# A change to a kernel

A Trainium2 kernel in raw Bass. Each change is traced through the code before it is run; then its result is given, and at the end why.

## The inputs

From the reference program:

~~~python
D_MODEL = 1024
BATCH = 1
SEQ = 512
DEPTH = 2
HEAD_DIM = 64
ROT_DIM = HEAD_DIM // 4
ROPE_THETA = 500000.0
A_GROUPS = ((128, 1), (512, 4), (2048, 16))
A_HEADS = 8
B_HEADS = D_MODEL // (2 * HEAD_DIM)
D_FF = ((8 * D_MODEL // 3 + 255) // 256) * 256
CONV_WIDTH = 3
Q_BLOCK = 128
N_A_LAYERS = DEPTH // 2
N_B_LAYERS = DEPTH - N_A_LAYERS
NORM_EPS = 1e-6
SUBLN_EPS = 1e-5
NEG_INF = -1e30
kernel_name = "yoco_dilated_diffattn_convffn_block"
~~~

The reference program's inputs, by name, type and shape:

~~~text
x: float32 [1, 512, 1024]
c: float32 [1, 1024]
positions: int32 [1, 512]
mod_mix_w: float32 [2, 1024, 3072]
mod_mix_b: float32 [2, 3072]
mod_ffn_w: float32 [2, 1024, 3072]
mod_ffn_b: float32 [2, 3072]
norm_pre_mix: float32 [2, 1024]
norm_post_mix: float32 [2, 1024]
norm_pre_ffn: float32 [2, 1024]
norm_post_ffn: float32 [2, 1024]
ffn_w_gate: float32 [2, 1024, 2816]
ffn_w_up: float32 [2, 1024, 2816]
ffn_conv_w: float32 [2, 3, 2816]
ffn_conv_b: float32 [2, 2816]
ffn_w_down: float32 [2, 2816, 1024]
a_w_qkv: float32 [1, 1024, 4608]
a_w_o: float32 [1, 512, 1024]
kv_norm: float32 [1024]
kv_mod_w: float32 [1024, 2048]
kv_mod_b: float32 [2048]
b_w_k: float32 [1024, 1024]
b_w_v: float32 [1024, 1024]
b_w_q: float32 [1, 1024, 1024]
b_lambda_q1: float32 [1, 64]
b_lambda_k1: float32 [1, 64]
b_lambda_q2: float32 [1, 64]
b_lambda_k2: float32 [1, 64]
b_subln: float32 [1, 128]
b_w_o: float32 [1, 1024, 1024]
~~~

## The kernel

This version passes the check below. Parts that the changes do not touch are left out, as marked.

~~~python
import math
from contextlib import ExitStack
import numpy as np
import concourse.bass as bass
from concourse import mybir
F32 = mybir.dt.float32
F32R = mybir.dt.float32r
BF16 = mybir.dt.bfloat16
I32 = mybir.dt.int32
ALU = mybir.AluOpType
ACT = mybir.ActivationFunctionType
AX = mybir.AxisListType
P = 128
HEAD_DIM = 64
# ... lines 15 to 19 left out
SCORE_SCALE = HEAD_DIM ** -0.5
LAYER_B = 1
LAM_INIT = 0.8 - 0.6 * math.exp(-0.3 * LAYER_B)
CLASSES = 4
# ... lines 24 to 27 left out
        self.stream, self.k, self.step, self.before = stream, k, step, before
class Count:
    def __init__(self, eng):
        self.eng, self.n, self.turn, self.per = eng, {}, None, {}
# ... lines 32 to 36 left out
        per = self.per.get(sig.stream, 0)
        assert per % sig.k == 0 and value > 0, (sig.stream, per, event)
        return sig.sems[event % sig.k], (self.turn * (per // sig.k * sig.step) + value if per else value)
    def done(self, sig, ahead=0):
        return self._number(sig, ahead, 1)
    def here(self, sig, ahead=0):
        event = self.n.get(sig.stream, 0) + ahead
        return sig.sems[event % sig.k], sig.step
    def at(self, stream, k):
        assert self.turn is None or self.per.get(stream, 0) % k == 0, (stream, k)
        return self.n.get(stream, 0) % k
    def passed(self, stream, events=1):
        self.n[stream] = self.n.get(stream, 0) + events
    def loop(self, turns, **per):
        return _Loop(self, turns, per)
class _Loop:
    def __init__(self, count, turns, per):
        self.count, self.turns, self.per = count, turns, per
# ... lines 55 to 58 left out
        c.turn, c.per = self.fori.__enter__(), self.per
# ... lines 60 to 69 left out
        c.turn, c.per = None, {}
        return False
def yoco_trunk(nc, x, c, positions, mod_mix_w, mod_mix_b, mod_ffn_w, mod_ffn_b,
# ... lines 73 to 76 left out
    _, T, D = x.shape
    FF = ffn_w_gate.shape[2]
    DT = D // P
    FT = FF // P
    NT = T // P
    A_INNER = a_w_o.shape[1]
    PAIRS = A_INNER // P
# ... lines 84 to 90 left out
    MIX, FFN, KV = (0, 3 * DT), (6 * DT, 9 * DT), 12 * DT
    NMOD = 14 * DT
    C_ROW, PRE_MIX, POST_MIX, PRE_FFN, POST_FFN, KVN = 0, DT, 3 * DT, 5 * DT, 7 * DT, 9 * DT
    NVEC = 10 * DT
    CONV = 4 * FT
    with ExitStack() as ctx:
        def sb(name, shape, dt=F32, where=ctx):
            return where.enter_context(nc.sbuf_tensor(name, shape, dt))
# ... lines 99 to 103 left out
        macc = sb("macc", [P, DT, P])
        identf = sb("identf", [P, P])
        onesf = sb("onesf", [P, P])
        identb = sb("identb", [P, P], BF16)
        band = sb("band", [P, 7 * P], BF16)
        near = sb("near", [P, 2 * P], BF16)
        causal = sb("causal", [P, T], BF16)
        cosT = sb("cosT", [P, T])
        sinT = sb("sinT", [P, T])
# ... lines 113 to 123 left out
        tmp = sb("tmp", [P, 4, T])
        gb = sb("gb", [P, D])
        nmax = sb("nmax", [P, 2, 2])
        den = sb("den", [P, 4, 2])
        rden = sb("rden", [P, NT, 2])
# ... lines 129 to 132 left out
        Y_SUM, Y_RMS, X_SUM, X_RMS = (stat[:, j * NT:(j + 1) * NT] for j in range(4))
        ffn_mem, l0_mem, l1_mem = ExitStack(), ExitStack(), ExitStack()
        with ffn_mem:
            hhi = sb("hhi", [P, DT, T], F32R, ffn_mem)
            hlo = sb("hlo", [P, DT, T], F32R, ffn_mem)
            ghi = sb("ghi", [P, FT, T], F32R, ffn_mem)
# ... lines 139 to 145 stand in the diff
            prob = sb("prob", [P, 2, 6 * P], F32, l0_mem)
            probT = sb("probT", [P, 2, 6 * P], F32, l0_mem)
# ... lines 148 to 153 stand in the diff
            xn0 = sb("xn0", [P, NT, D], F32, start_mem)
            rows = sb("rows", [P, 4, P], F32, start_mem)
            row1 = sb("row1", [1, 5, P], F32, start_mem)
# ... lines 157 to 159 left out
            ang = sb("ang", [P, 3, T], F32, start_mem)
# ... lines 161 to 170 left out
            qkB1 = sb("qkB1", [P, 2, T], F32, l1_mem)
# ... lines 172 to 191 left out
            return ctx.enter_context(nc.psum_tensor(name, shape, F32))
        ps = pb("ps", [P, 8, T])
        accs, scores, turned, pv_acc = ps[:, 0:3, :], ps[:, 3:5, :], [ps[:, 5, :], ps[:, 6, :]], ps[:, 7, :]
# ... lines 195 to 200 stand in the diff
            return Signal(nc, ctx, name, stream, k, step, before)
        w_landed = signal("w_landed", "chunk", 3, 16)
        hi_ready = signal("hi_ready", "chunk")
        lo_ready = signal("lo_ready", "chunk")
        chunk_used = signal("chunk_used", "chunk")
        acc_free = signal("acc_free", "bank", 3)
        t_ready = signal("t_ready", "tjob")
# ... lines 208 to 214 stand in the diff
        pv_ready = signal("pv_ready", "unit")
        o_out = signal("o_out", "unit", before=1)
        o_square = signal("o_square", "unit1")
        o_var = signal("o_var", "unit1")
# ... lines 219 to 224 stand in the diff
        y_done = signal("y_done", "ydone")
        y_summed = signal("y_summed", "tok")
        y_rms = signal("y_rms", "tok")
# ... lines 228 to 238 left out
        h_ready = signal("h_ready", "h")
# ... lines 240 to 244 left out
        s_chain = signal("s_chain", "schain")
# ... lines 246 to 251 left out
        masks_ready = signal("masks_ready", "masks_ready")
# ... lines 253 to 262 left out
        sines_ready = signal("sines_ready", "sines_ready")
# ... lines 264 to 266 left out
        x_scaled = signal("x_scaled", "x_scaled")
        m_known = signal("m_known", "m_known")
# ... lines 269 to 275 stand in the diff
            return slice(j * P, (j + 1) * P)
        def by_class(ap):
            return ap.rearrange("p (i c) -> p c i", c=CLASSES)
        def classed(ap):
            return ap.rearrange("p (c i) -> p c i", c=CLASSES)
        def score_mask0(cls):
            return band[:, (3 - cls) * P:(3 - cls) * P + T]
        block = ctx.enter_context(nc.Block())
        @block.sync
        def _(sp):
            at = Count(sp)
            def load(src, cols=P):
                sp.wait_ge(*at.done(lo_ready, -3))
                k = src.shape[1]
                dst = raw[:, at.at("chunk", 3), 0:k * cols].rearrange("p (k n) -> p k n", n=cols)
# ... lines 291 to 300 left out
            for dst, src in ((PRE_MIX, norm_pre_mix), (POST_MIX, norm_post_mix), (PRE_FFN, norm_pre_ffn), (POST_FFN, norm_post_ffn)):
                sp.dma_start(rows[dst:dst + 2 * DT, 0, :], src.rearrange("l (r n) -> (l r) n", n=P)).then_inc(*at.here(vec_landed))
            sp.dma_start(rows[KVN:KVN + DT, 0, :], kv_norm.rearrange("(r n) -> r n", n=P)).then_inc(*at.here(vec_landed))
            sp.dma_start(x_tok[:], x[0].rearrange("(t p) d -> p t d", p=P)).then_inc(*at.here(x_landed))
            for j in range(DT):
                sp.dma_start(mstart[:, j], columns(mod_mix_w[0], 2 * P * j, 2 * P)).then_inc(mods_landed[j].sems[0], 16)
            def load_pair(start):
# ... lines 308 to 315 stand in the diff
                    load(columns(ffn_w_gate[layer], ft * P))
                    load(columns(ffn_w_up[layer], ft * P))
                for ft in range(FT):
# ... lines 319 to 338 left out
        def _(pe):
            at = Count(pe)
            def product(out_, w, rhs_hi, rhs_lo, first, last):
                slot, cols = w
                pe.matmul(out_, whi[:, slot, cols], rhs_hi, start=first, stop=False)
                pe.matmul(out_, whi[:, slot, cols], rhs_lo, start=False, stop=False)
                return pe.matmul(out_, wlo[:, slot, cols], rhs_hi, start=False, stop=last)
            def project(rhs, k0, k1, ksteps=DT, first=True, last=True, stride=P, col0=0, done=True, open_=True):
                bank = acc[at.at("bank", 3)]
                slot = at.at("chunk", 3)
                if open_:
                    if first:
                        pe.wait_ge(*at.done(acc_free, -3))
                    pe.wait_ge(*at.done(lo_ready))
                for k in range(k0, k1):
                    mm = product(bank[:], (slot, slice(k * stride + col0, k * stride + col0 + P)), rhs[0](k), rhs[1](k),
                                 first and k == 0, last and k == ksteps - 1)
                if done:
                    mm.then_inc(*at.here(chunk_used))
                    at.passed("chunk")
                    if last:
                        at.passed("bank")
            def keep_warm(n, bank=None):
                for _ in range(n):
                    pe.matmul((pv_acc if bank is None else bank), identb[:], causal[:], start=True, stop=True)
# ... lines 364 to 381 left out
            def tiles(hi, lo, base=0):
                return (lambda k: hi[:, base + k, :]), (lambda k: lo[:, base + k, :])
# ... lines 384 to 389 left out
            def turn_tiles(srcs):
                bank = job()
                for j, s in enumerate(srcs):
                    ins = pe.transpose(bank[:, tile_cols(j)], s, identf[:])
                job_done(ins)
            def mod_columns(n0, n):
                pe.wait_ge(*at.done(m_summed, -1))
                columns_of([macc[:, n0 + j, :] for j in range(n)])
# ... lines 398 to 524 left out
            for j0, j1 in ((0, 3), (3, 5)):
                pe.wait_ge(*at.done(m0_summed, j1 - 1))
                bank = job()
                for j in range(j0, j1):
                    for half in range(2):
                        ins = pe.matmul(bank[:, 2 * (j - j0) + half:2 * (j - j0) + half + 1], macc0[:, 2 * DVE_MODS[j] + half, :],
                                        onesf[:, 0:1], start=True, stop=True)
                job_done(ins)
# ... lines 533 to 603 stand in the diff
                enter((h, h, h), (0, 0, 0))
                for n in range(2 * FT):
                    if n > 2:
                        project(h, 0, DT)
                    ft = n // 2
# ... lines 609 to 683 left out
        def _(act):
            at = Count(act)
            def split_head(ahead=2):
                slot = (at.n.get("chunk", 0) + ahead) % 3
                act.wait_ge(*at.done(w_landed, ahead))
                act.wait_ge(*at.done(chunk_used, ahead - 3))
                act.activation(whi[:, slot, :], raw[:, slot, :], ACT.Copy).then_inc(*at.here(hi_ready, ahead))
            def job_ready():
                act.wait_ge(*at.done(t_ready))
                return turned[at.at("tjob", 2)]
            def job_read(ins):
                ins.then_inc(*at.here(t_free))
                at.passed("tjob")
# ... lines 697 to 787 left out
            for t in range(NT):
                act.activation(junk(0), x_tok[:, t, :], ACT.Square, scale=D ** -0.5,
                               accum_out=X_SUM[:, t:t + 1]).then_inc(*at.here(x_squared))
# ... lines 791 to 793 left out
            for t in range(NT):
                act.activation(xn0[:, t, :], x_tok[:, t, :], ACT.Copy, scale=X_RMS[:, t:t + 1]).then_inc(*at.here(x_scaled))
                at.passed("x_scaled")
            for k in range(DT):
                bank = job_ready()
# ... lines 799 to 805 stand in the diff
            split_head(2)
            at.passed("tjob", 3 + len(PE_MODS) + 3)
            act.wait_ge(*at.done(t_free, -1))
            act.wait_ge(*at.done(m_known))
            for k in range(DT):
                act.activation(hhi[:, k, :], z0[:, k, :], ACT.Identity, scale=presc[:, k:k + 1],
                               bias=modc[:, MIX[0] + k:MIX[0] + k + 1]).then_inc(*at.here(h_hi))
                at.passed("h")
            def read_head_of_o(dst, natural, scale=None):
                bank = job_ready()
                src = classed(bank[:]) if natural is not None else bank[:]
                func = dict(func=ACT.Copy) if scale is None else dict(func=ACT.Copy, scale=scale)
# ... lines 818 to 863 stand in the diff
                    base = layer * CONV
                    act.wait_ge(*at.done(chunk_used))
                    act.activation(tmp[:, 0, :], acc[at.at("bank", 3)], ACT.Identity,
                                   bias=convc[:, base + 3 * FT + ft:base + 3 * FT + ft + 1],
                                   scale=convc[:, base + 2 * FT + ft:base + 2 * FT + ft + 1]).then_inc(*at.here(tap_ready))
                    at.passed("chunk")
                    split_head()
                    act.wait_ge(*at.done(acc_free))
                    act.activation(tmp[:, 1, :], tmp[:, 0, :], ACT.Gelu_apprx_tanh).then_inc(*at.here(gelu_ready))
                    act.wait_ge(*at.done(acc_free, 1))
                    act.activation(ghi[:, ft, :], tmp[:, 2, :], ACT.Copy).then_inc(*at.here(g_hi))
# ... lines 875 to 880 left out
                    if ft in SPREADS:
                        spread_gain(SPREADS.index(ft))
# ... lines 883 to 888 stand in the diff
            act.preload_act_table(ACT.Exp)
            def head_body(attend, proj, back, head):
                units = 0
                def read_v():
                    act.wait_ge(*at.done(chunk_used))
                    act.activation(vB1, acc[at.at("bank", 3)][:], ACT.Copy).then_inc(*at.here(acc_free))
                for s in range(7):
# ... lines 896 to 900 left out
                    if attend and s < 4:
                        n, u = s, s % 2
                        L = (n + 1) * P
# ... lines 904 to 949 left out
        def _(dve):
            at = Count(dve)
            def chain(ins):
                ins.then_inc(*at.here(v_chain))
                dve.wait_ge(*at.done(v_chain))
                at.passed("vchain")
            def split_rest(ahead=2):
                slot = (at.n.get("chunk", 0) + ahead) % 3
                dve.wait_ge(*at.done(hi_ready, ahead))
                head = whi[:, slot, :].bitcast(F32)
                dve.tensor_tensor(wlo[:, slot, :], raw[:, slot, :], head, ALU.subtract).then_inc(*at.here(lo_ready, ahead))
            def job_ready():
                dve.wait_ge(*at.done(t_ready))
                return turned[at.at("tjob", 2)]
            def job_read(ins):
                ins.then_inc(*at.here(t_free))
                at.passed("tjob")
# ... lines 967 to 1047 left out
            def mod_columns(col, n):
                bank = job_ready()
                job_read(dve.tensor_tensor(modc[:, bass.ds(col, n)], bank[:, 0:n], bcol[:, bass.ds(col, n)], ALU.add))
# ... lines 1051 to 1066 left out
            def pre_scale(set_, col, gain):
                chain(dve.scalar_tensor_tensor(presc[:, set_ * DT:(set_ + 1) * DT], modc[:, col + DT:col + 2 * DT], 1.0,
                                               vcol[:, gain:gain + DT], ALU.add, ALU.mult))
            def post_gain(set_, col, gain):
                chain(dve.tensor_tensor(postg[:, set_ * DT:(set_ + 1) * DT], modc[:, col + 2 * DT:col + 3 * DT],
                                        vcol[:, gain:gain + DT], ALU.mult))
# ... lines 1073 to 1149 left out
            for j in PE_MODS:
                ins = dve.tensor_tensor(modc[:, 2 * j:2 * j + 2], modc[:, 2 * j:2 * j + 2], bcol[:, 2 * j:2 * j + 2], ALU.add)
            for chunk in range(3):
                split_rest(chunk)
            for pairs in (DVE_MODS[0:3], DVE_MODS[3:5]):
                bank = job_ready()
                for n, j in enumerate(pairs):
                    ins = dve.tensor_tensor(modc[:, 2 * j:2 * j + 2], bank[:, 2 * n:2 * n + 2], bcol[:, 2 * j:2 * j + 2], ALU.add)
# ... lines 1158 to 1165 left out
            for k in range(DT):
                if k >= 3:
                    dve.wait_ge(*at.done(h_ready, -3))
                dve.tensor_scalar(tmp[:, k % 3, :], z0[:, k, :], presc[:, k:k + 1], modc[:, MIX[0] + k:MIX[0] + k + 1],
                                  ALU.mult, ALU.add).then_inc(*at.here(h_full))
                dve.wait_ge(*at.done(h_full))
                dve.wait_ge(*at.done(h_hi))
                dve.tensor_tensor(hlo[:, k, :], tmp[:, k % 3, :], hhi[:, k, :].bitcast(F32), ALU.subtract).then_inc(*at.here(h_ready))
                at.passed("h")
            dve.wait_ge(*at.done(sines_ready, 1))
            chain(dve.tensor_scalar(sinT[:], sinT[:], small[:, RSIGN:RSIGN + 1], None, ALU.mult))
# ... lines 1177 to 1252 stand in the diff
            gain_diagonal(0, 1, tmp[:, 3, :])
            at.passed("tjob", 2)
            token_stage(PAIRS, buffers_a, [(hhi, hlo, 1, FFN[0])])
            def mod_start(pair):
                return MIX[1] + 2 * pair if pair < 12 else KV + 2 * (pair - 12)
            def ffn(layer, pairs, start, gain):
                def tap(t, ft):
                    col = layer * CONV + t * FT + ft
                    return convc[:, col:col + 1]
                def feature_tile(ft):
                    bank = acc[at.at("bank", 3)]
                    dve.wait_ge(*at.done(tap_ready))
                    for t, shift in ((1, 1), (0, 2)):
                        conv = tmp[:, 0, shift:T]
                        ins = dve.scalar_tensor_tensor(conv, bank[:, 0:T - shift], tap(t, ft), conv, ALU.mult, ALU.add)
# ... lines 1268 to 1319 left out
            def join(n):
                L = (n + 1) * P
# ... lines 1322 to 1328 left out
            def head_body(attend, proj, back, head):
                units = 0
                for s in range(8):
                    if attend and 1 <= s <= 3:
                        join(s - 1)
                    if attend and s < 4:
                        L = (s + 1) * P
                        dve.wait_ge(*at.done(s_ready))
                        dve.tensor_reduce(nmax[:, s % 2, :], scores_of(s, proj)[:, :, 0:L], AX.X, ALU.max, negate=True).then_inc(*at.here(maxed))
# ... lines 1338 to 1340 left out
                    if proj and s == 5:
                        dve.wait_ge(*at.done(qk_hi))
                        at.passed("turnover1")
                        dve.tensor_tensor(klo1[:], qkB1[:, 1, :], khi1[:].bitcast(F32), ALU.subtract)
                        dve.scalar_tensor_tensor(qlo1[:], qkB1[:, 0, :], SCORE_SCALE, qhi1[:].bitcast(F32),
# ... lines 1346 to 1352 stand in the diff
                        at.passed("chunk")
                        at.passed("bank")
# ... lines 1355 to 1388 left out
        def _(pool):
            at = Count(pool)
            def chain(ins):
                ins.then_inc(*at.here(g_chain))
                pool.wait_ge(*at.done(g_chain))
                at.passed("gchain")
# ... lines 1395 to 1417 left out
            def token_stage(norms):
# ... lines 1419 to 1421 left out
                def of_x(t):
                    pool.wait_ge(*at.done(x_summed, t))
                    chain(rms(X_RMS, X_SUM, slice(t, t + 1)))
                    pool.tensor_scalar(rdiag[:, t, :], identf[:], X_RMS[:, t:t + 1], None, ALU.mult).then_inc(*at.here(x_rms, t))
# ... lines 1426 to 1433 left out
            rms(X_RMS, X_SUM, slice(0, NT)).then_inc(*at.here(x_scale))
            def fetch_mod(w, col, half):
                pool.wait_ge(*at.done(m_summed, -2))
# ... lines 1437 to 1455 stand in the diff
                    w, first = ((mod_ffn_w[1], -DT) if layer else (mod_mix_w[1], 0) if pair < 12 else
                                (kv_mod_w, 12) if pair < PAIRS_0 else (mod_ffn_w[1], PAIRS_0))
# ... lines 1458 to 1514 left out
~~~

## The check

Each version is built for the chip and then run in the instruction-level simulator with its race detector on. The run must end, and the outputs must be finite and agree with the reference within bounds. A version can fail by a data race, a semaphore race, a deadlock, NaN or inf, wrong values, a read of memory that it has not written, or a refusal by the build. The simulator fills memory that was never written with NaN and refuses most reads of bytes that still belong to an earlier tile.

## Change 1, to the kernel above

~~~diff
--- before.py
+++ after.py
@@ -139,7 +139,7 @@
             glo = sb("glo", [P, FT, T], F32R, ffn_mem)
         with l0_mem:
             sb("h_area0", [P, 2 * DT, T], F32, l0_mem)
-            qkA = sb("qkA", [P, 6, T], F32, l0_mem)
+            qhi, qlo, khi0, klo0 = (sb(name, [P, 3, T], F32R, l0_mem) for name in ("qhi", "qlo", "khi0", "klo0"))
             vA = sb("vA", [P, 3, NT, P], F32, l0_mem)
             qkB = sb("qkB", [P, 6, T], F32, l0_mem)
             vB = sb("vB", [P, 3, T], F32, l0_mem)
@@ -148,6 +148,7 @@
             osb = sb("osb", [P, NT, P], F32, l0_mem)
             ohi = sb("ohi", [P, PAIRS, T], F32R, l0_mem)
             olo = sb("olo", [P, PAIRS, T], F32R, l0_mem)
+            masks = sb("masks", [P, CLASSES, 10 * P], BF16, l0_mem)
         with ExitStack() as start_mem:
             mstart = sb("mstart", [P, DT, DT, 2 * P], F32, start_mem)
             macc0 = sb("macc0", [P, 2 * DT, P], F32, start_mem)
@@ -195,6 +196,14 @@
         acc = [accs[:, b, :] for b in range(3)]
         def scores_of(s, proj):
             return scores if proj or s % 2 == 0 else accs[:, 0:2, :]
+        pair_scores = ps[:, 2:5, :]
+        flat_scores = pair_scores.rearrange("p b n -> p (b n)")
+        def head_scores(hh):
+            return flat_scores[:, hh * 6 * P:(hh + 1) * 6 * P]
+        def head_prob(p, hh, proj):
+            if proj or p % 2 == 0:
+                return prob[:, hh, :]
+            return qkB[:, 0:3, :].rearrange("p a n -> p (a n)")[:, hh * 6 * P:(hh + 1) * 6 * P]
         def token_bank(t):
             return ps[:, 2 * t:2 * t + 2, :]
         def signal(name, stream, k=1, step=1, before=0):
@@ -208,7 +217,7 @@
         t_free = signal("t_free", "tjob", 2)
         m_landed = signal("m_landed", "mod", 2, 16)
         m_summed = signal("m_summed", "mod", before=2)
-        s_ready = signal("s_ready", "unit")
+        s_ready = signal("s_ready", "unit", before=-8 * PAIRS)
         maxed = signal("maxed", "unit")
         exped = signal("exped", "unit", before=1)
         joined = signal("joined", "unit1")
@@ -219,6 +228,12 @@
         o_rms = signal("o_rms", "unit1")
         o_normed = signal("o_normed", "unit1")
         roped = signal("roped", "rope")
+        pair_free = signal("pair_free", "abank", 2)
+        ps_ready = signal("ps_ready", "punit")
+        qk_heads = signal("qk_heads", "gsplit")
+        qk_rests = signal("qk_rests", "gsplit")
+        table_natural = signal("table_natural", "table_natural")
+        masks_laid = signal("masks_laid", "masks_laid")
         b_to_a = signal("b_to_a", "turnover")
         qk_hi = signal("qk_hi", "turnover1")
         diag_ready = signal("diag_ready", "diag")
@@ -269,7 +284,6 @@
         m0_summed = signal("m0_summed", "m0_summed")
         stored = signal("stored", "stored", 1, 16)
         KINDS = [(g, w) for g in range(3) for w in (1, 0, 2)]
-        A_TJOBS = 3 + 2 * 8 + 1
         VECS, TABLES, ROWS = 6, 7, 6
         PE_MODS, DVE_MODS = (0, 2, 5), (1, 3, 4, 6, 7)
         def tile_cols(j):
@@ -308,8 +322,8 @@
                 for g, w in KINDS:
                     load(columns(a_w_qkv[0][:, (g * 3 + w) * A_INNER:(g * 3 + w + 1) * A_INNER], start))
             load_pair(0)
-            with at.loop(PAIRS - 1, chunk=9) as turn:
-                load_pair(turn * P + P)
+            for pair in range(1, PAIRS):
+                load_pair(pair * P)
             load_rows(a_w_o[0], PAIRS)
             def load_ffn(layer):
                 def gate_up(ft):
@@ -533,71 +547,107 @@
             pe.wait_ge(*at.done(lam_ready))
             bank = job()
             job_done(pe.matmul(bank[:, 0:1], onesf[0:1, :], lams[0:1, 4:5], start=True, stop=True))
-            def pair_body(attend, proj):
+            def first_pair():
                 h = tiles(hhi, hlo)
-                for s in range(10):
-                    if proj and not attend and s == 0:
-                        project_three(h)
-                    elif attend and proj and s == 8:
-                        project(h, 0, DT // 2, done=False)
-                    elif proj and s < 9 and (attend or s > 2):
-                        project(h, 0, DT)
-                    if attend and s == 0:
-                        for g in range(3):
-                            if g == 0:
-                                pe.wait_ge(*at.done(acc_free, -2 if proj else -1))
-                            if g == 0 and not proj:
-                                pe.wait_ge(*at.done(acc_free, -2))
-                                pe.wait_ge(*at.done(acc_free, -3))
-                            turn_tiles([vB[:, g, tile_cols(t)] for t in range(NT)])
-                        pe.wait_ge(*at.done(b_to_a))
-                        at.passed("turnover")
-                    if attend and s < 8:
-                        hh, cls = s // 4, s % 4
-                        r = slice(hh * HEAD_DIM, (hh + 1) * HEAD_DIM)
-                        sc = scores_of(s, proj)
-                        pe.wait_ge(*at.done(exped, -1 if proj or s == 0 else -2))
-                        pe.matmul(sc[:, 0, :], identb[:], score_mask0(cls), start=True, stop=False)
-                        pe.matmul(sc[:, 0, :], qkA[r, 0, tile_cols(cls)], qkA[r, 1, :], start=False, stop=True)
-                        pe.matmul(sc[:, 1, 0:2 * P], identb[:], near[:], start=True, stop=False, skip_group_check=True)
-                        for g in (1, 2):
-                            mm = pe.matmul(sc[:, 1, tile_cols(g - 1)], qkA[r, 2 * g, tile_cols(cls)],
-                                           qkA[r, 2 * g + 1, tile_cols(cls)], start=False, stop=(g == 2), skip_group_check=True)
-                        mm.then_inc(*at.here(s_ready))
-                        at.passed("unit")
-                    if attend and not proj and s < 9:
-                        keep_warm(2, acc[2])
-                    if attend and 1 <= s <= 8:
-                        u = (s - 1) % 2
-                        pe.wait_ge(*at.done(exped, -2 if s < 8 else -1))
-                        turn_tiles([prob[:, u, tile_cols(e)] for e in range(4)])
-                        turn_tiles([prob[:, u, tile_cols(e)] for e in (4, 5)])
-                    if attend and proj and s == 8:
-                        project(h, DT // 2, DT, open_=False)
-                    if attend and 2 <= s <= 9:
-                        u, hh, cls = (s - 2) % 2, (s - 2) // 4, (s - 2) % 4
-                        back = -4 if s <= 8 else -2
-                        pe.wait_ge(*at.done(t_free, back))
-                        pe.wait_ge(*at.done(t_free, back + 1))
-                        unit = {True: -3, False: -2}[s < 8] if s < 9 else -1
-                        pe.wait_ge(*at.done(o_out, unit - 1))
-                        cols = slice(hh * HEAD_DIM, (hh + 1) * HEAD_DIM)
-                        vs = [vA[:, 0, e, cols] for e in range(4)] + [vA[:, g, cls, cols] for g in (1, 2)]
-                        for e, v in enumerate(vs):
-                            mm = pe.matmul(pv_acc[:, 0:HEAD_DIM], probT[:, u, tile_cols(e)], v, start=(e == 0), stop=(e == 5))
-                        mm.then_inc(*at.here(pv_ready, unit))
-                if attend:
-                    at.passed("mod", DT)
-                    mod_columns(0, 4)
-                    mod_columns(4, 4)
-                if attend:
-                    pe.wait_ge(*at.done(o_out, -1))
-                    turn_tiles([osb[:, t, :] for t in range(NT)])
-            pair_body(False, True)
-            pe.wait_ge(*at.done(masks_ready))
-            with at.loop(PAIRS - 1, chunk=9, bank=9, tjob=A_TJOBS + 2, unit=8, turnover=1, mod=DT):
-                pair_body(True, True)
-            pair_body(True, False)
+                project_three(h)
+                for n in range(6):
+                    project(h, 0, DT)
+            def attend_pair(proj, first):
+                h = tiles(hhi, hlo)
+                def part(half):
+                    bank = ps[:, at.at("abank", 2), :]
+                    slot = at.at("chunk", 3)
+                    if half == 0:
+                        pe.wait_ge(*at.done(pair_free, -2))
+                        pe.wait_ge(*at.done(lo_ready))
+                    for k in range(half * DT // 2, (half + 1) * DT // 2):
+                        mm = product(bank, (slot, slice(k * P, (k + 1) * P)), h[0](k), h[1](k), k == 0, k == DT - 1)
+                    if half:
+                        mm.then_inc(*at.here(chunk_used))
+                        at.passed("chunk")
+                        at.passed("abank")
+                def group_scores(hh, g, cls, passes):
+                    r = slice(hh * HEAD_DIM, (hh + 1) * HEAD_DIM)
+                    for n in passes:
+                        q, k = ((qhi, khi0), (qhi, klo0), (qlo, khi0))[n]
+                        keys = slice(0, T) if g == 0 else tile_cols(cls)
+                        out_ = pair_scores[:, 2 * hh, :] if g == 0 else pair_scores[:, 1, tile_cols(2 * hh + g - 1)]
+                        mm = pe.matmul(out_, q[r, g, tile_cols(cls)], k[r, g, keys], start=(n == 0), stop=(n == 2), skip_group_check=True)
+                    return mm
+                def scores_pair(p):
+                    if p:
+                        pe.wait_ge(*at.done(maxed, 2 * p - 1))
+                    for a, b in ((0, 1), (1, 0)):
+                        for n in range(3):
+                            group_scores(a, 0, p, (n,))
+                            for g in (1, 2):
+                                mm = group_scores(b, g, p, (n,))
+                    mm.then_inc(*at.here(ps_ready, p))
+                def turn_prob(p, hh):
+                    pe.wait_ge(*at.done(exped, 2 * p + hh))
+                    src = head_prob(p, hh, proj)
+                    turn_tiles([src[:, tile_cols(e)] for e in range(4)])
+                    turn_tiles([src[:, tile_cols(e)] for e in (4, 5)])
+                def values(p, hh, back):
+                    pe.wait_ge(*at.done(t_free, back))
+                    pe.wait_ge(*at.done(t_free, back + 1))
+                    pe.wait_ge(*at.done(o_out, 2 * p + hh - 1))
+                    cols = slice(hh * HEAD_DIM, (hh + 1) * HEAD_DIM)
+                    wide, close = [vA[:, 0, e, cols] for e in range(4)], [vA[:, g, p, cols] for g in (1, 2)]
+                    for e, v in enumerate(close + wide if hh else wide + close):
+                        mm = pe.matmul(pv_acc[:, cols], probT[:, hh, tile_cols(e)], v, start=(e == 0), stop=(e == 5))
+                    mm.then_inc(*at.here(pv_ready, 2 * p + hh))
+                if first:
+                    for b in range(3):
+                        pe.wait_ge(*at.done(acc_free, -1 - b))
+                else:
+                    pe.wait_ge(*at.done(pair_free, -1))
+                    pe.wait_ge(*at.done(pair_free, -2))
+                for g in range(3):
+                    turn_tiles([vB[:, g, tile_cols(t)] for t in range(NT)])
+                pe.wait_ge(*at.done(qk_rests, 2))
+                at.passed("gsplit", 3)
+                if proj:
+                    for p in range(CLASSES):
+                        scores_pair(p)
+                        part(0)
+                        if p:
+                            values(p - 1, 1, -2)
+                        part(1)
+                        turn_prob(p, 0)
+                        part(0)
+                        turn_prob(p, 1)
+                        part(1)
+                        values(p, 0, -4)
+                    part(0)
+                    values(3, 1, -2)
+                    part(1)
+                else:
+                    scores_pair(0)
+                    for p in range(CLASSES):
+                        if p < 3:
+                            scores_pair(p + 1)
+                        keep_warm(2, acc[0])
+                        turn_prob(p, 0)
+                        if p:
+                            values(p - 1, 1, -4)
+                        keep_warm(2, acc[0])
+                        turn_prob(p, 1)
+                        values(p, 0, -4)
+                    keep_warm(4, acc[0])
+                    values(3, 1, -2)
+                at.passed("unit", 2 * CLASSES)
+                at.passed("punit", CLASSES)
+                at.passed("mod", DT)
+                mod_columns(0, 4)
+                mod_columns(4, 4)
+                pe.wait_ge(*at.done(o_out, -1))
+                turn_tiles([osb[:, t, :] for t in range(NT)])
+            first_pair()
+            for pair in range(PAIRS):
+                attend_pair(pair < PAIRS - 1, pair == 0)
+            for b in range(2):
+                pe.wait_ge(*at.done(pair_free, -1 - b))
             token_stage(ohi, olo, PAIRS, (tmp[:, 2, :], tmp[:, 3, :]))
             def ffn(pairs, norms):
                 h = tiles(hhi, hlo)
@@ -799,7 +849,7 @@
                 job_read(act.activation(classed(z0[:, k, :]), by_class(bank), ACT.Copy))
             act.wait_ge(*at.done(angles_ready))
             for dst, j in ((sinT, 0), (cosT, 1)):
-                act.activation(dst[:], ang[:, j, :], ACT.Sin).then_inc(*at.here(sines_ready))
+                act.activation(classed(dst[:]), by_class(ang[:, j, :]), ACT.Sin).then_inc(*at.here(sines_ready))
                 at.passed("sines_ready")
             split_head(0)
             split_head(1)
@@ -818,46 +868,78 @@
                 act.activation(dst, src, **func).then_inc(*at.here(s_chain))
                 at.passed("schain")
                 at.passed("tjob")
-            def pair_body(attend, proj, pair):
-                def read_v(s):
+            def heads_of_qk(g):
+                at.passed("rope", 2)
+                act.wait_ge(*at.done(roped, -1))
+                act.activation(khi0[:, g, :], qkB[:, 2 * g + 1, :], ACT.Copy)
+                act.activation(qhi[:, g, :], qkB[:, 2 * g, :], ACT.Copy, scale=SCORE_SCALE).then_inc(*at.here(qk_heads))
+                at.passed("gsplit")
+            def first_pair():
+                for s in range(9):
                     if s % 3 == 2:
                         act.wait_ge(*at.done(chunk_used))
-                        act.activation(vB[:, s // 3, :], acc[at.at("bank", 3)][:], ACT.Copy).then_inc(*at.here(acc_free))
+                        act.activation(vB[:, s // 3, :], acc[at.at("bank", 3)], ACT.Copy).then_inc(*at.here(acc_free))
                     at.passed("chunk")
                     at.passed("bank")
-                for s in range(10):
-                    if proj and s < (8 if attend else 9):
-                        read_v(s)
-                        if not attend:
-                            split_head()
-                    if attend and s == 0:
-                        for g in range(3):
-                            bank = job_ready()
-                            job_read(act.activation(vA[:, g].rearrange("p t n -> p (t n)"), bank[:], ACT.Copy))
-                    if attend and s < 8:
-                        u = s % 2
-                        act.wait_ge(*at.done(maxed))
-                        act.activation(prob[:, u, :], scores_of(s, proj).rearrange("p b n -> p (b n)")[:, 0:6 * P], ACT.Exp,
-                                       bias=nmax[:, u, 0:1], accum_out=den[:, s % 4, 0:1]).then_inc(*at.here(exped))
-                        at.passed("unit")
-                    if attend and 1 <= s <= 8:
-                        u = (s - 1) % 2
-                        for c0, c1 in ((0, 4 * P), (4 * P, 6 * P)):
-                            bank = job_ready()
-                            job_read(act.activation(probT[:, u, c0:c1], bank[:, 0:c1 - c0], ACT.Copy))
-                    if attend and proj and s == 8:
-                        read_v(s)
-                    if attend and proj and s < 9:
-                        split_head()
-                if attend:
-                    at.passed("tjob", 2)
-                    dst = ohi[:, bass.ds(pair, 1), :].rearrange("p a (i c) -> p (a c) i", c=CLASSES)
-                    read_head_of_o(dst, True)
+                    split_head()
+                    if s == 3:
+                        act.wait_ge(*at.done(masks_ready))
+                        act.wait_ge(*at.done(h_ready, -1))
+                        for cls in range(CLASSES):
+                            for copy in range(2):
+                                act.activation(masks[:, cls, copy * 6 * P:copy * 6 * P + 4 * P], score_mask0(cls), ACT.Copy)
+                            ins = act.activation(masks[:, cls, 4 * P:6 * P], near[:], ACT.Copy)
+                        ins.then_inc(*at.here(masks_laid))
+                for g in range(3):
+                    heads_of_qk(g)
+            def attend_pair(proj, pair):
+                def exp(p):
+                    for hh in range(2):
+                        src = head_prob(p, hh, proj)
+                        act.wait_ge(*at.done(maxed, 2 * p + hh))
+                        act.activation(src, src, ACT.Exp, scale=-1.0, bias=nmax[:, hh, p % 2:p % 2 + 1],
+                                       accum_out=den[:, p, hh:hh + 1]).then_inc(*at.here(exped, 2 * p + hh))
+                def read_prob(hh):
+                    for c0, c1 in ((0, 4 * P), (4 * P, 6 * P)):
+                        bank = job_ready()
+                        job_read(act.activation(probT[:, hh, c0:c1], bank[:, 0:c1 - c0], ACT.Copy))
+                def chunk(s):
+                    if s % 3 == 2:
+                        act.wait_ge(*at.done(chunk_used))
+                        act.activation(vB[:, s // 3, :], ps[:, at.at("abank", 2), :], ACT.Copy).then_inc(*at.here(pair_free))
+                    at.passed("chunk")
+                    at.passed("abank")
+                    split_head()
+                for g in range(3):
+                    bank = job_ready()
+                    job_read(act.activation(vA[:, g].rearrange("p t n -> p (t n)"), bank, ACT.Copy))
+                if proj:
+                    for p in range(CLASSES):
+                        exp(p)
+                        chunk(2 * p)
+                        read_prob(0)
+                        read_prob(1)
+                        chunk(2 * p + 1)
+                        if p == 3:
+                            for g in range(3):
+                                heads_of_qk(g)
+                    chunk(8)
+                else:
+                    exp(0)
+                    for p in range(CLASSES):
+                        if p < 3:
+                            exp(p + 1)
+                        read_prob(0)
+                        read_prob(1)
+                at.passed("unit", 2 * CLASSES)
+                at.passed("tjob", 2)
+                read_head_of_o(classed_o(ohi, pair), True)
+            def classed_o(a, pair):
+                return a[:, pair, :].rearrange("p (i c) -> p c i", c=CLASSES)
             act.preload_act_table(ACT.Exp)
-            pair_body(False, True, 0)
-            with at.loop(PAIRS - 1, chunk=9, bank=9, tjob=A_TJOBS + 2, unit=8, schain=1) as turn:
-                pair_body(True, True, turn)
-            pair_body(True, False, PAIRS - 1)
+            first_pair()
+            for pair in range(PAIRS):
+                attend_pair(pair < PAIRS - 1, pair)
             token_stage(PAIRS, buffers_a, [(hhi, 1, FFN[0])], True)
             def ffn(layer, pairs):
                 def feature_tile(ft):
@@ -883,6 +965,13 @@
                 act.preload_act_table(ACT.Gelu_apprx_tanh)
                 for ft in range(FT):
                     feature_tile(ft)
+                    if layer == 0 and ft in (12, 13):
+                        table = (cosT, sinT)[ft - 12]
+                        act.activation(by_class(tmp[:, 3, :]), classed(table[:]), ACT.Copy).then_inc(*at.here(table_natural))
+                        act.wait_ge(*at.done(table_natural))
+                        act.activation(table[:], tmp[:, 3, :], ACT.Copy).then_inc(*at.here(table_natural, 1))
+                        act.wait_ge(*at.done(table_natural, 1))
+                        at.passed("table_natural", 2)
             ffn(0, PAIRS_0)
             token_stage(FT, buffers_ffn, [(khi, 2, KV), (hhi, 3, MIX[1])])
             at.passed("rope", 6 * PAIRS)
@@ -1177,76 +1266,94 @@
             dve.tensor_scalar(cosT[:], cosT[:], small[:, RMASK:RMASK + 1], small[:, RKEEP:RKEEP + 1], ALU.mult, ALU.add).then_inc(*at.here(tables_ready))
             dve.wait_ge(*at.done(tables_ready))
             partner = [(i + ROT_HALF) % (2 * ROT_HALF) if i < 2 * ROT_HALF else i for i in range(32)]
-            def rope(dst, classes):
-                bank = acc[at.at("bank", 3)]
+            def rope(dst, bank, free):
                 part, whole = tmp[:, 0, :], tmp[:, 1, :]
                 dve.wait_ge(*at.done(chunk_used))
                 dve.wait_ge(*at.done(roped, -1))
-                if classes:
-                    dve.tensor_tensor(classed(whole), classed(bank[:]), by_class(cosT[:]), ALU.mult)
-                else:
-                    dve.tensor_tensor(whole, bank[:], cosT[:], ALU.mult)
-                dve.stream_shuffle(part, bank[:], partner).then_inc(*at.here(acc_free))
-                dve.wait_ge(*at.done(acc_free))
-                if classes:
-                    chain(dve.tensor_tensor(classed(part), classed(part), by_class(sinT[:]), ALU.mult))
-                else:
-                    chain(dve.tensor_tensor(part, part, sinT[:], ALU.mult))
+                dve.tensor_tensor(whole, bank, cosT[:], ALU.mult)
+                dve.stream_shuffle(part, bank, partner).then_inc(*at.here(free))
+                dve.wait_ge(*at.done(free))
+                chain(dve.tensor_tensor(part, part, sinT[:], ALU.mult))
                 dve.tensor_tensor(dst, part, whole, ALU.add).then_inc(*at.here(roped))
                 at.passed("rope")
-            def turn_over(dst, src, groups):
-                dve.wait_ge(*at.done(roped, -1))
-                to, from_ = (a[:].rearrange("p (g w) n -> p g w n", g=groups) for a in (dst, src))
-                dve.tensor_scalar(to[:, :, 0], from_[:, :, 0], SCORE_SCALE, None, ALU.mult)
-                dve.tensor_copy(to[:, :, 1], from_[:, :, 1]).then_inc(*at.here(b_to_a))
-                at.passed("turnover")
-            def pair_body(attend, proj, pair, mod_col):
-                for s in range(10):
-                    if proj and s < 9:
-                        g, kind = KINDS[s]
-                        if kind != 2:
-                            rope(qkB[:, 2 * g + kind, :], True)
-                        at.passed("chunk")
-                        at.passed("bank")
-                        if not attend:
-                            split_rest()
-                    if attend and s < 8:
-                        dve.wait_ge(*at.done(s_ready))
-                        dve.tensor_reduce(nmax[:, s % 2, 0:1], scores_of(s, proj).rearrange("p b n -> p (b n)")[:, 0:6 * P],
-                                          AX.X, ALU.max, negate=True).then_inc(*at.here(maxed))
-                        at.passed("unit")
-                    if attend and proj and s < 8:
-                        split_rest()
-                    if attend and 2 <= s <= 9:
-                        hh, cls = (s - 2) // 4, (s - 2) % 4
-                        unit = -3 if s < 8 else s - 10
-                        dve.wait_ge(*at.done(pv_ready, unit))
-                        chain(dve.reciprocal(rden[:, 0, 0:1], den[:, cls, 0:1]))
-                        dve.tensor_scalar(osb[:, cls, hh * HEAD_DIM:(hh + 1) * HEAD_DIM], pv_acc[:, 0:HEAD_DIM],
-                                          rden[:, 0, 0:1], None, ALU.mult).then_inc(*at.here(o_out, unit))
-                    if attend and proj and s == 8:
-                        split_rest()
-                    if attend and 1 <= s <= 8:
-                        mod_half(macc, (s - 1) // 2, (s - 1) % 2)
-                if attend:
-                    at.passed("tjob", A_TJOBS - 1)
+            def rests_of_qk(g):
+                dve.wait_ge(*at.done(qk_heads))
+                dve.tensor_tensor(klo0[:, g, :], qkB[:, 2 * g + 1, :], khi0[:, g, :].bitcast(F32), ALU.subtract)
+                dve.scalar_tensor_tensor(qlo[:, g, :], qkB[:, 2 * g, :], SCORE_SCALE, qhi[:, g, :].bitcast(F32),
+                                         ALU.mult, ALU.subtract).then_inc(*at.here(qk_rests))
+                at.passed("gsplit")
+            def first_pair():
+                for s in range(9):
+                    g, kind = KINDS[s]
+                    if kind != 2:
+                        rope(qkB[:, 2 * g + kind, :], acc[at.at("bank", 3)], acc_free)
+                    at.passed("chunk")
+                    at.passed("bank")
+                    split_rest()
+                for g in range(3):
+                    rests_of_qk(g)
+                dve.wait_ge(*at.done(masks_laid))
+            def attend_pair(proj, pair, mod_col):
+                def maxima(p):
+                    dve.wait_ge(*at.done(ps_ready, p))
+                    for hh in range(2):
+                        dve.tensor_tensor_reduce(head_prob(p, hh, proj), head_scores(hh), masks[:, p, hh * 4 * P:hh * 4 * P + 6 * P], -1.0, 3e38,
+                                                 ALU.add, ALU.min, nmax[:, hh, p % 2:p % 2 + 1]).then_inc(*at.here(maxed, 2 * p + hh))
+                def chunk(s):
+                    g, kind = KINDS[s]
+                    if kind != 2:
+                        if s == 0:
+                            dve.wait_ge(*at.done(qk_rests, -1))
+                        rope(qkB[:, 2 * g + kind, :], ps[:, at.at("abank", 2), :], pair_free)
+                    at.passed("chunk")
+                    at.passed("abank")
+                    split_rest()
+                def normalised(p, hh):
+                    dve.wait_ge(*at.done(pv_ready, 2 * p + hh))
+                    cols = slice(hh * HEAD_DIM, (hh + 1) * HEAD_DIM)
+                    chain(dve.reciprocal(rden[:, 0, 0:1], den[:, p, hh:hh + 1]))
+                    dve.tensor_scalar(osb[:, p, cols], pv_acc[:, cols], rden[:, 0, 0:1], None, ALU.mult).then_inc(*at.here(o_out, 2 * p + hh))
                 if proj:
-                    turn_over(qkA, qkB, 3)
-                if attend:
-                    mod_columns(mod_col, 4)
-                    mod_columns(mod_col + 4, 4)
-                    bank = job_ready()
-                    dve.wait_ge(*at.done(s_chain))
-                    at.passed("schain")
-                    hi, lo = (a[:, bass.ds(pair, 1), :].rearrange("p a (i c) -> p (a c) i", c=CLASSES) for a in (ohi, olo))
-                    job_read(dve.tensor_tensor(lo, classed(bank[:]), hi.bitcast(F32), ALU.subtract))
-            pair_body(False, True, 0, None)
-            with at.loop(PAIRS - 1, chunk=9, bank=9, rope=6, tjob=A_TJOBS + 2, unit=8, turnover=1, mod=DT, schain=1,
-                         vchain=14 + DT * (DT // 2 - 1)) as turn:
-                pair_body(True, True, turn, turn * DT + FFN[0])
-            pre_scale(1, FFN[0], PRE_FFN)
-            post_gain(1, FFN[0], POST_FFN)
-            pair_body(True, False, PAIRS - 1, MIX[0] + 2 * DT)
+                    for p in range(CLASSES):
+                        maxima(p)
+                        chunk(2 * p)
+                        if p:
+                            normalised(p - 1, 1)
+                        mod_half(macc, p, 0)
+                        chunk(2 * p + 1)
+                        normalised(p, 0)
+                        mod_half(macc, p, 1)
+                    for g in range(3):
+                        rests_of_qk(g)
+                    chunk(8)
+                    normalised(3, 1)
+                else:
+                    maxima(0)
+                    for p in range(CLASSES):
+                        if p < 3:
+                            maxima(p + 1)
+                        if p:
+                            normalised(p - 1, 1)
+                        mod_half(macc, p, 0)
+                        normalised(p, 0)
+                        mod_half(macc, p, 1)
+                    normalised(3, 1)
+                at.passed("unit", 2 * CLASSES)
+                at.passed("punit", CLASSES)
+                at.passed("tjob", 3 + 4 * 2 * CLASSES // 2)
+                mod_columns(mod_col, 4)
+                mod_columns(mod_col + 4, 4)
+                bank = job_ready()
+                dve.wait_ge(*at.done(s_chain))
+                at.passed("schain")
+                hi, lo = (a[:, pair, :].rearrange("p (i c) -> p c i", c=CLASSES) for a in (ohi, olo))
+                job_read(dve.tensor_tensor(lo, classed(bank), hi.bitcast(F32), ALU.subtract))
+            first_pair()
+            for pair in range(PAIRS):
+                if pair == PAIRS - 1:
+                    pre_scale(1, FFN[0], PRE_FFN)
+                    post_gain(1, FFN[0], POST_FFN)
+                attend_pair(pair < PAIRS - 1, pair, FFN[0] + pair * DT if pair < PAIRS - 1 else MIX[0] + 2 * DT)
             dve.wait_ge(*at.done(t_free, -1))
             post_gain(0, MIX[0], POST_MIX)
             gain_diagonal(0, 0, tmp[:, 2, :])
@@ -1346,7 +1453,7 @@
                                                  ALU.mult, ALU.subtract).then_inc(*at.here(b_to_a))
                         at.passed("turnover")
                     if proj and s in (1, 3):
-                        rope(qkB1[:, 1 if s == 1 else 0, :], False)
+                        rope(qkB1[:, 1 if s == 1 else 0, :], acc[at.at("bank", 3)], acc_free)
                     if attend and s == 3:
                         join(3)
                     if proj and s in (1, 3, 5):
@@ -1437,19 +1544,12 @@
                 src = w[half * DT // 2 * P:(half + 1) * DT // 2 * P, bass.ds(col, 2 * P)].rearrange("(k p) n -> p k n", p=P)
                 pool.dma_start(mraw[:, at.at("mod", 2)], src).then_inc(*at.here(m_landed))
                 at.passed("mod")
-            def pair_body(proj, w=None, col=None):
-                for s in range(9):
-                    if w is not None and s < DT:
-                        fetch_mod(w, col + s // 2 * (2 * P), s % 2)
-                    if proj:
-                        at.passed("bank")
-                if proj:
-                    at.passed("turnover")
-            pair_body(True)
-            with at.loop(PAIRS - 1, bank=9, turnover=1, mod=DT) as turn:
-                pair_body(True, mod_ffn_w[0], turn * D)
-            pair_body(False, mod_mix_w[0], 2 * D)
-            at.passed("tjob", PAIRS * (A_TJOBS + 2))
+            for pair in range(PAIRS):
+                for half in range(DT):
+                    if pair < PAIRS - 1:
+                        fetch_mod(mod_ffn_w[0], pair * D + half // 2 * (2 * P), half % 2)
+                    else:
+                        fetch_mod(mod_mix_w[0], 2 * D + half // 2 * (2 * P), half % 2)
             token_stage(True)
             def ffn(layer):
                 def fetch_pair(pair):
~~~

### Trace

1. Hunks in order.
- Memory: `qkA` becomes `qhi, qlo, khi0, klo0`, and `masks` is added.
- PSUM views: `pair_scores` is banks 2 to 4, and `head_scores` is added; `head_prob` picks `prob` or a slice of `qkB`.
- Signals: `s_ready` gets `before=-8 * PAIRS`. New are `pair_free`, `ps_ready`, `qk_heads`, `qk_rests`, `table_natural` and `masks_laid`.
- SP: the pair loop is unrolled.
- PE: scores for two heads with three products per group; projections go to banks 0 and 1.
- ACT: sine tables in class order, split of q and k, masks laid, exp in place, tables turned back during the ffn.
- DVE: `rope` takes a bank and a signal; `tensor_tensor_reduce` gives masked scores and maxima.
- Pool: the loop is unrolled and its `bank`, `turnover` and `tjob` counts go.

2. Space. `turn_over`-era pool code ran `mod_ffn_w[0]` over PAIRS - 1 turns of D columns, and 3 D columns fit PAIRS = 4. FF = 2816, so FT = 22. `ffn_mem` holds 16384 + 16384 + 45056 + 45056 = 122880 bytes per partition. `l0_mem` now holds 32768 + 4 × 6144 + 6144 (`vA`) + 12288 + 6144 + 6144 + 6144 + 2048 + 8192 + 8192 + 10240 = 122880. The printed areas are equal, so the overlay does not outgrow `ffn_mem`.

3. Do `masks` (the last 10 KiB) overwrite start-up data still in use? ACT lays them after `act.wait_ge(*at.done(masks_ready))` and `act.wait_ge(*at.done(h_ready, -1))`, and ACT's `h` count stands at DT, so every `z0` read by DVE is past. The exact start-area layout is left out. DVE's first read of `masks` follows `masks_laid`. Closed as far as printed.

4. Layout of head 1. `head_scores(1)` is flat columns 768 to 1535: bank 3 columns 256 to 511, then bank 4. It holds near tiles first, then the wide ones. The mask slice `4P:10P` is near, then the second copy of the wide mask. `values` uses `close + wide if hh`. These agree. For the exp, `src` is -(s + m) and the accumulated value is its minimum, so `scale=-1.0` with that bias gives exp(s - max). DVE takes one PSUM and one SBUF tensor, which the Trainium skill's PSUM page allows.

5. Buffer reuse. `scores_pair(p)` waits for `maxed` event 2p - 1, the second head of p - 1, so banks 2 to 4 are free. In a projecting pair `prob` is rewritten by `maxima(p + 1)` after `ps_ready` of p + 1, which PE issues after `turn_prob(p, 1)`. Matmuls complete in order, so that is safe. In the last pair the two buffers alternate, and `scores_pair(p + 2)` stands after `turn_prob(p, 1)`. `pv_acc` is guarded by `o_out` 2p + hh - 1. Projections alternate banks 0 and 1 behind `pair_free` -2; the first pair waits for three `acc_free` events. Closed.

6. Written bits in bank 3. For (a, b) = (0, 1), n = 0: head 0 group 0 starts in bank 2; head 1 group 1 starts at columns 256 to 383 of bank 3; head 1 group 2 starts at 384 to 511 of the same bank, with `start=(n == 0)`. The Trainium skill's PSUM page states that a first matmul clears the bits of the whole 2 KiB bank in the quadrants it writes, here all four. The bits of group 1 are now clear. At n = 1 group 1's matmul with `start=False` therefore overwrites the head product with qhi·klo, and n = 2 adds qlo·khi. The main product of group 1 is lost; group 2 is whole. The second turn does the same to head 0. `skip_group_check=True` silences the check on groups. The old code opened both column ranges with one `near` matmul. This gives finite, wrong scores in every class of every pair.

7. Sine tables. `sinT` and `cosT` come out in class order for layer 0. At ft 12 and 13 ACT turns them back through `tmp[:, 3, :]`, which the printed ffn lines do not use (they use 0, 1 and 2). Each of the two copies is followed by its own wait. Layer 1 reads them much later. Nothing printed breaks here.

8. Counts on ACT for stream `rope`. The old ACT `pair_body` never passed it, so after layer 0 the program had `at.passed("rope", 6 * PAIRS)`, which is 24. The new `heads_of_qk` does `at.passed("rope", 2)`: three calls in `first_pair` give 6, and three in each of the 3 projecting pairs give 18, a total of 24. Is the old catch-up line gone? No: it stands as a context line after `token_stage(FT, buffers_ffn, ...)`. ACT's count becomes 48 when layer 1 begins.

9. What does DVE deliver? Layer 0 increments `roped` 6 × 4 = 24 times. Layer 1 ropes at `s in (1, 3)` of each of B_HEADS = 8 heads, so 16 more, 40 in all. ACT must learn from DVE that `qkB1` is written before it makes `khi1` and `qhi1` (DVE waits on `qk_hi` for them). The catch-up line exists to number such a wait, and the only signal printed on stream `rope` is `roped`. The wait itself is in left-out lines. If it waits on `roped`, its first value lies near 50, beyond 40.

10. Consequence: ACT would block in the first head of layer 1. DVE stops at `dve.wait_ge(*at.done(qk_hi))` at s = 5, and PE stops behind it. Nothing else can raise `roped`. Within layer 0 the new counts are right: in `heads_of_qk(0)` the value is 2, after the first k and q ropes, and each next group adds 2.

11. Remaining counts. `s_ready` is not raised in layer 0; `unit` still advances 8 per pair, 32 in all, and `before=-8 * PAIRS` takes 32 off. `turnover` is dropped by PE, DVE and Pool alike. Pool also drops `bank` and `tjob`; whether it waits on those streams later is in left-out lines. `tjob` per pair on DVE is 3 + 16 before the two mod jobs, matching PE's 3 + 4 × 4.

12. Weighing. Two faults stand. The bit clearing in bank 3 damages values in layer 0 but stays silent until the outputs are compared. The doubled `rope` count on ACT, 48 against 24, would stop the run in layer 1 before any comparison, on every schedule, provided the unseen ACT wait uses `roped`, as the catch-up line strongly suggests. The forecast is a hang, with wrong values as the next most likely result.

Verdict before the run: it deadlocks (chance of passing: 5 in 100).

### Result

The version failed with a data race.

~~~text
PsumBankConflict: PSUM bank conflict (core 0): PE WRITE(ps) and the earlier PE WRITE(ps) both use PSUM bank 3, partitions 0-31, and nothing orders them: the earlier instruction is PE instruction #337 and engine PE is only synchronized with PE instructions through #320. PSUM collision: two Tensor Engine matmuls from different row tiles (stationary operands at SBUF partitions 64 and 0, tiling mode 64x128) write the same PSUM bank quadrant (partitions 0-127 and 0-127) without ordering. The PE array runs different row tiles of one tiling mode concurrently; on trn2 this is NRT error 1004 (PSUM_COLLISION) at 4 or more fp32 columns per matmul and silently wrong sums at 1-2 columns.
Prior Instruction I-878 :  PE Matmult out=[dt.float32@ps_set+1920:[[4096, 128], [1, 128]]] in=[dt.float32r@khi0_set+99328:[[1536, 64], [1, 128]], dt.float32r@qlo_set+99328:[[1536, 64], [1, 128]]] start_tensor_calc=False stop_tensor_calc=True tile_size=(64, 128) tile_position=(64, 0) 
Current Instruction I-880 :  PE Matmult out=[dt.float32@ps_set+1536:[[4096, 128], [1, 128]]] in=[dt.float32r@khi0_set+512:[[1536, 64], [1, 128]], dt.float32r@qhi_set+512:[[1536, 64], [1, 128]]] start_tensor_calc=True stop_tensor_calc=False tile_size=(64, 128) tile_position=(0, 0) 
~~~

## Trying a fix

Prior I-878 writes `ps` element 1920, bank 3 column 384: head 1, group 2, `qlo`·`khi0`, row tile 64. Current I-880 writes 1536, column 0: head 0, group 1, row tile 0. New `scores_pair` swaps heads in bank 3 between its turns. Only queue order separates them. A repair can make PE wait for the first turn's last near product; waiting just before the second turn's near product leaves bank 4's first product free. Step 6 holds: `start=(n == 0)` in group 2 clears group 1's bits, so groups 0 and 1 alone may start. Steps 8 and 9 hold: ACT counts 48 ropes against 24, so the old catch-up goes. Pool lost 88 `tjob` events and 9 `bank` events; later unprinted waits likely number from them.

~~~diff
--- before.py
+++ after.py
@@ -231,4 +231,5 @@
         pair_free = signal("pair_free", "abank", 2)
         ps_ready = signal("ps_ready", "punit")
+        near_done = signal("near_done", "punit")
         qk_heads = signal("qk_heads", "gsplit")
         qk_rests = signal("qk_rests", "gsplit")
@@ -573,5 +574,5 @@
                         keys = slice(0, T) if g == 0 else tile_cols(cls)
                         out_ = pair_scores[:, 2 * hh, :] if g == 0 else pair_scores[:, 1, tile_cols(2 * hh + g - 1)]
-                        mm = pe.matmul(out_, q[r, g, tile_cols(cls)], k[r, g, keys], start=(n == 0), stop=(n == 2), skip_group_check=True)
+                        mm = pe.matmul(out_, q[r, g, tile_cols(cls)], k[r, g, keys], start=(n == 0 and g < 2), stop=(n == 2), skip_group_check=True)
                     return mm
                 def scores_pair(p):
@@ -581,6 +582,10 @@
                         for n in range(3):
                             group_scores(a, 0, p, (n,))
+                            if a and n == 0:
+                                pe.wait_ge(*at.done(near_done, p))
                             for g in (1, 2):
                                 mm = group_scores(b, g, p, (n,))
+                        if b:
+                            mm.then_inc(*at.here(near_done, p))
                     mm.then_inc(*at.here(ps_ready, p))
                 def turn_prob(p, hh):
@@ -975,5 +980,4 @@
             ffn(0, PAIRS_0)
             token_stage(FT, buffers_ffn, [(khi, 2, KV), (hhi, 3, MIX[1])])
-            at.passed("rope", 6 * PAIRS)
             act.preload_act_table(ACT.Exp)
             def head_body(attend, proj, back, head):
@@ -1551,4 +1555,6 @@
                     else:
                         fetch_mod(mod_mix_w[0], 2 * D + half // 2 * (2 * P), half % 2)
+            at.passed("bank", len(KINDS))
+            at.passed("tjob", PAIRS * (3 + 2 * 8 + 3))
             token_stage(True)
             def ffn(layer):
~~~

`near_done` orders the row tiles within each class, and the `maxed` chain orders classes. Group 2's first product finds cleared bits and overwrites, so all three products survive. ACT enters layer 1 at rope 24, DVE's own count. The risks are one more semaphore, Pool waits that stand in left-out lines, and a hidden conflict over `tmp[:, 3, :]` or the start-up overlay. The printed counts agree, so a pass is somewhat more likely than not. Chance of passing: 58 in 100.

The patched version passed the check.

The run confirms the patched version in the simulator, and it was not run on a chip. The patch cures the race. In the second turn only bank 4's first product may still run before the first turn's last near product is complete. The bits, rope and Pool hunks were not tested alone. "9 `bank` events" is false: Pool lost 9 × PAIRS = 36, and the patch adds the 9 that PE still passes. Both Pool counts rest on a guess at left-out waits.

## Why change 1 failed

The deciding rule is in the message and in the Trainium skill's PSUM page: different row tiles of one tiling mode may not write one bank and quadrant at the same time, and queue order does not prevent it. The outputs are 128 columns wide, so on a chip the unordered pair could be expected to raise error 1004. In the kernel before the change each unit used one head, and the `exped` wait came before the next write to that unit's banks.

The trace in hindsight. Step 5 went wrong. It tested banks 2 to 4 against their reader only (`maxed`) and never PE against PE. Its remark that matmuls complete in order was made about `prob` and holds there; it does not keep two row tiles out of one bank. Step 6 even listed both heads' writes to bank 3. The slice `r` beside the `(0, 1), (1, 0)` order showed the race in the first pair, long before layer 1. Step 12 therefore ranked wrongly.

Step 6's cleared bits are a real fault by the PSUM page, though no run failed on them alone. The patched version starts only groups 0 and 1. Head 0's group 1 still clears bank 3 in the second turn, which is harmless because head 1's sums there are complete. The doubled `rope` count of steps 8 to 10 is likely real as well, but the hang was never seen. The patched version drops `at.passed("rope", 6 * PAIRS)`.

To carry over. When a change interleaves matmuls whose operands start at different partitions, list the row tiles that write each PSUM bank in turn. Wherever the row tile changes between two writes of one tiling mode to one bank and quadrant, check that a wait on the earlier write's completion, direct or through a chain of waits, or an explicit drain orders them. Also check that no group clears the bits of another that is still open in the same bank and quadrant.
